# A change to a kernel

A Trainium2 kernel in raw Bass. Each change is traced through the code before it is run; then its result is given, and at the end why.

## The inputs

From the reference program:

~~~python
D_MODEL = 1024
BATCH = 1
SEQ = 512
DEPTH = 1
DEC_BATCH = 8
DEC_SEQ = 4
PAST_LEN = 4096
PAGE_SIZE = 128
W_MIX = 512
N_BRANCH = 4
RG_BLOCKS = 8
RG_BLOCK = W_MIX // RG_BLOCKS
RG_CONV = 4
RG_C = 8.0
CONF_CONV = 31
POOL_WINDOWS = (2, 4, 8, 16)
POOL_GROUPS = len(POOL_WINDOWS)
POOL_GW = W_MIX // POOL_GROUPS
POOL_BUF = max(POOL_WINDOWS) - 1
SC_CONV = 3
D_FF = -(-8 * D_MODEL // (3 * 256)) * 256
IN_COLS = 8 * W_MIX + N_BRANCH * D_MODEL
ALPHA = (2 * DEPTH) ** 0.25
BETA = (8 * DEPTH) ** -0.25
LN_EPS = 1e-5
kernel_name = "hybrid_rglru_conformer_pool_shortconv_decode_step"
~~~

The reference program's inputs, by name, type and shape:

~~~text
x_prompt: float32 [1, 512, 1024]
x_sample: float32 [8, 4, 1024]
state_rglru_h: float32 [1, 8, 512]
state_rglru_conv: float32 [1, 8, 3, 512]
state_conformer_conv: float32 [1, 8, 30, 512]
state_pool: float32 [1, 8, 15, 512]
state_shortconv: float32 [1, 8, 2, 512]
w_in: float32 [1, 1024, 8192]
rg_conv_w: float32 [1, 4, 512]
rg_conv_b: float32 [1, 512]
rg_w_a: float32 [1, 8, 64, 64]
rg_b_a: float32 [1, 512]
rg_w_x: float32 [1, 8, 64, 64]
rg_b_x: float32 [1, 512]
rg_lambda: float32 [1, 512]
cf_conv_w: float32 [1, 31, 512]
cf_conv_b: float32 [1, 512]
cf_ln_g: float32 [1, 512]
cf_ln_b: float32 [1, 512]
pool_w: float32 [1, 4, 128, 128]
pool_scale: float32 [1, 512]
sc_conv_w: float32 [1, 3, 512]
w_branch: float32 [1, 4, 512, 1024]
w_out: float32 [1, 1024, 1024]
ln1_g: float32 [1, 1024]
ln1_b: float32 [1, 1024]
w_ff_gate: float32 [1, 1024, 2816]
w_ff_up: float32 [1, 1024, 2816]
w_ff_down: float32 [1, 2816, 1024]
ln2_g: float32 [1, 1024]
ln2_b: float32 [1, 1024]
~~~

## The kernel

This version passes the check below. Parts that the changes do not touch are left out, as marked.

~~~python
from contextlib import ExitStack
import concourse.bass as bass
from concourse import mybir
F32 = mybir.dt.float32
F32R = mybir.dt.float32r
ALU = mybir.AluOpType
ACT = mybir.ActivationFunctionType
ds = bass.ds
P = 128
D = 1024
W = 512
SEQ = 512
B, T = 8, 4
NT = SEQ + B * T
HALF = NT // 2
FF = 2816
KD, KW, KF = D // P, W // P, FF // P
RING = 4
RG_TAPS, CF_TAPS, SC_TAPS, POOL_BUF = 4, 31, 3, 15
ALPHA = 2.0 ** 0.25
EPS = 1e-5
A_X, A_GATE, B_VAL, B_GATE, C_IN, D_B, D_C, D_H = range(8)
# ... lines 23 to 25 left out
U_MIX = KW * 8
U_OUT = U_MIX + 4 * 2 * KD
# ... lines 28 to 31 left out
M_CONV, M_SC, M_H = 0, B * (RG_TAPS - 1), B * (RG_TAPS - 1) + B * (SC_TAPS - 1)
V_RGW = M_H + B
V_RGB, V_BA, V_BX, V_LAM = V_RGW + 4, V_RGW + 5, V_RGW + 6, V_RGW + 7
V_CFW = V_RGW + 8
V_CFB = V_CFW + CF_TAPS
# ... lines 37 to 43 stand in the diff
        self.start = 0
    def link(self, ins):
        ins.then_inc(self.sem, 1)
        self.local += 1
        return self.base + self.local
    def after(self, value):
        self.eng.wait_ge(self.sem, value)
    def enter(self, i, per):
        self.start += self.local if isinstance(self.base, int) else 0
        self.base, self.local, self.per = i * per + self.start, 0, per
    def leave(self, count):
        assert self.local == self.per, (self.local, self.per)
        self.start += self.per * count
        self.base, self.local = self.start, 0
    def flush(self):
        self.start += self.local
        self.base, self.local = self.start, 0
def build(nc, i_, o_):
    with ExitStack() as ctx:
        def sem(name):
            return ctx.enter_context(nc.semaphore(name))
        CH = NT * 4
        base = (nc.sbuf_base + 63) // 64 * 64
        top = [base]
        def take(nbytes):
            at = top[0]
# ... lines 70 to 73 left out
        def at(name, shape, dt, offset):
            name_of[0] = name
            return nc.alloc_sbuf_tensor_at(name, shape, dt, offset=offset)
        def new(name, shape, dt):
            n = 4
            for s in shape[1:]:
                n *= s
            name_of[0] = name
            return at(name, shape, dt, take(n))
# ... lines 83 to 88 left out
        at_s = take(4 * CH)
        ident = new("ident", [P, P], F32)
        ones = new("ones", [P, P], F32)
        miscT = new("miscT", [P, KW, M_ROWS], F32)
        at_v = top[0]
        confT = new("confT", [P, KW, B * 30], F32)
# ... lines 95 to 101 stand in the diff
        bn_rs = new("bn_rs", [P, SEQ // P + 1, 2], F32)
        h_last = new("h_last", [P, KW, 1 + B], F32)
        at_r = top[0]
        merged = at("merged", [P, KD, NT], F32, at_f)
        S = [at(f"scr{j}", [P, NT], F32, at_s + j * CH) for j in range(4)]
        y = [new(f"y{j}", [P, 2 * KW, NT], F32R) for j in range(3)]
        xc = new("xc", [P, KW, NT], F32)
        agate = new("agate", [P, KW, NT], F32)
        bconv = new("bconv", [P, KW, NT], F32)
        sm_hi = new("sm_hi", [P, 12, P], F32R)
        sm_lo = new("sm_lo", [P, 12, P], F32R)
        at_sig = take(2 * CH)
        at_u = take(5 * CH)
        at_st = at_u + 4 * 400
# ... lines 116 to 118 left out
        st_sc = at("st_sc", [16, P], F32, at_st + 4 * 8 * P)
        sig = [at(f"sig{j}", [P, NT], F32, at_sig + j * CH) for j in range(2)]
        sq_th = at("sq_th", [P, KW, NT], F32, at_u)
        pool_t = at("pool_t", [P, KW, NT], F32, at_u)
        bsq = at("bsq", [P, KW, NT], F32, at_s)
        at_sm = at_r + 6 * KW * CH + 3 * KW * CH
# ... lines 125 to 136 stand in the diff
        assert at_r + 2 * KF * CH <= nc.sbuf_usable_end
        NTILE = SEQ // P
        r_tok = at("r_tok", [P, NTILE, D], F32, at_f)
        at_t = at_r + 2 * KF * CH
        rs_tok = at("rs_tok", [B * T, D], F32, at_t)
        g_row = at("g_row", [P, D], F32, at_t + 4 * D)
# ... lines 143 to 153 left out
        PAD_A, PAD_B, PAD_C, PAD_D = RG_TAPS - 1, CF_TAPS - 1, POOL_BUF, SC_TAPS - 1
        t2 = [at_f]
        def pad(name, n, dt=F32):
            off = t2[0]
            t2[0] += (4 * n + 31) // 32 * 32
            assert t2[0] <= at_s + 4 * CH, name
            return at(name, [P, n], dt, off)
        def padded(w):
            return w + SEQ + B * (w + T)
        ax_pad = pad("ax_pad", padded(PAD_A))
        glu_pad = pad("glu_pad", padded(PAD_B))
# ... lines 165 to 171 stand in the diff
            return main[:, 2 * s:2 * s + 2, 0:HALF]
        def aslot(s):
            return aux[:, 2 * s:2 * s + 2, 0:HALF]
        def halves(ap):
            return ap.rearrange("p (h n) -> p h n", h=2)
        def steps(ap):
            return ap.rearrange("p (b t) -> p b t", b=B)
        def pr(buf, w, first, n=SEQ):
            return buf[:, first:first + n]
        def sa(buf, w, first, n=T, b0=0, b1=B):
            return steps(buf[:, w + SEQ:w + SEQ + B * (w + T)])[:, b0:b1, first:first + n]
# ... lines 183 to 186 left out
        sm_hi_ready, sm_lo_ready = sem("sm_hi_ready"), sem("sm_lo_ready")
        consts = sem("consts")
# ... lines 189 to 196 left out
        tile_out = [sem("tile_out0"), sem("tile_out1")]
        glu_made, db_used, cin_used, ax_used = map(
            sem, ("glu_made", "db_used", "cin_used", "ax_used"))
# ... lines 200 to 210 stand in the diff
            sem, ("bsq_ready", "bvar_ready", "bstd_ready", "bnorm_ready", "bsig_ready"))
        merged_ready = sem("merged_ready")
        r_ready, rsq_ready, stat_done = sem("r_ready"), sem("rsq_ready"), sem("stat_done")
# ... lines 214 to 238 left out
        def _(sp):
            nc.disable_value_cache = True
            def unit(u, s, src):
                if not (isinstance(u, int) and u < RING):
                    sp.wait_ge(w_lo_ready, u - (RING - 1))
                sp.dma_start(raw[s][:, 0:src.shape[1], :], src).then_inc(raw_landed[s], 16)
# ... lines 245 to 288 left out
            for dst, name in ((g_row, "ln2_g"), (b_row, "ln2_b")):
                sp.dma_start(dst[:, :], i_[name].to_broadcast([P, D])).then_inc(row_vecs, 16)
# ... lines 291 to 298 left out
            for n, (rdy, cnt, dst, src) in enumerate((
# ... lines 300 to 303 left out
                sp.dma_start(dst, src).then_inc(stored, 16)
            sp.wait_ge(stored, 16 * 7)
            sp.wait_ge(tails_stored, 1 + 9 * 16 * KW)
            nc.disable_value_cache = False
        @block.gpsimd
        def _(pool):
            pool.memset(ident[:, :], 0.0).then_inc(consts, 1)
            pool.wait_ge(consts, 1)
            pool.affine_select(out=ident[:, :], in_=ident[:, :], compare_op=ALU.not_equal, fill=1.0,
                               base=0, pattern=[[-1, P]], channel_multiplier=1).then_inc(ident_ready, 1)
            pool.memset(sm_raw[:, :, :], 0.0).then_inc(sm_zeroed, 1)
            pool.memset(ones[:, :], 1.0).then_inc(consts, 1)
            pool.memset(glu_pad[:, 0:PAD_B], 0.0).then_inc(glu_made, 1)
            pool.memset(dch_pad[:, 0:PAD_D], 0.0)
            pool.memset(cin_pad[:, 0:PAD_C], 0.0).then_inc(cin_used, 1)
# ... lines 319 to 331 stand in the diff
            def lo(u, s, n):
                pool.wait_ge(w_hi_ready, u + 1)
                pool.tensor_tensor(w_lo[s][:, 0:n, :], raw[s][:, 0:n, :], w_hi[s][:, 0:n, :].bitcast(F32),
                                   ALU.subtract).then_inc(w_lo_ready, 1)
            with pool.Fori(0, 1) as i:
                for u in range(RING):
                    lo(i * RING + u, u, 8)
# ... lines 339 to 348 stand in the diff
                for u in range(RING):
                    lo(i * RING + (U_OUT + u), u, 8)
            for k in range(KD):
                pool.wait_ge(x1_hi_ready, k + 1)
                pool.tensor_tensor(x_lo[:, k, :], merged[:, k, :], x_hi[:, k, :].bitcast(F32),
                                   ALU.subtract).then_inc(x1_lo_ready, 1)
# ... lines 355 to 357 left out
            with pool.Fori(0, KD // 4) as i:
                for j in range(12):
                    lo(i * 12 + (U_DOWN + j), j % RING, DOWN_SPLIT[j % 3])
            pool.wait_ge(row_vecs, 32)
            pool.wait_ge(row_normed, 1)
            pool.tensor_tensor(r_tok[:, 3, :], r_tok[:, 3, :], g_row[:, :], ALU.mult).then_inc(pool_rows, 1)
            pool.wait_ge(pool_rows, 1)
# ... lines 365 to 371 stand in the diff
            def u_quot(u, s):
                return (u - s) * (16 // RING) + 16
            small = ((misc_tok[M_CONV:M_SC, :], rows3(i_["state_rglru_conv"])),
# ... lines 375 to 393 left out
            for dst, src in small:
                act.dma_start(dst, src).then_inc(small_landed, 16)
            for k in range(KD):
                act.wait_ge(turned, k + 1)
                bank = (main, aux)[k // 4]
                act.activation(x_hi[:, k, 0:SEQ], bank[:, k % 4, :], ACT.Copy).then_inc(x_hi_ready, 1)
            act.wait_ge(turned, KD + 1)
            act.activation(x_hi[:, :, SEQ:NT], main[:, 0, 0:256].rearrange("p (k n) -> p k n", k=KD),
                           ACT.Copy).then_inc(x_hi_ready, 1)
            hi(0, 0)
            for g in range(2):
                act.wait_ge(turned, KD + 3 + g)
                act.activation(confT[:, 2 * g:2 * g + 2, :],
                               main[:, 2 + g, 0:480].rearrange("p (c n) -> p c n", c=2), ACT.Copy)\
                   .then_inc(conf_ready if g == 0 else tile_out[1], 1)
# ... lines 409 to 414 left out
            act.activation(spv[:, 1, :], spv[:, 0, :], ACT.Exp).then_inc(z_ready, 1)
            act.wait_ge(sm_landed, 5 * 16)
            act.activation(sm_hi[:, :, :], sm_raw[:, :, :], ACT.Copy).then_inc(sm_hi_ready, 1)
            def in_tile(idx, c):
# ... lines 419 to 422 left out
                out_sem = tile_out[idx % 2]
                if kind == B_VAL:
                    act.wait_ge(glu_made, c + 1)
                    act.activation(halves(b_val[:, :]), ps, ACT.Copy).then_inc(out_sem, 1)
                elif kind == B_GATE:
                    act.activation(halves(b_sig[:, :]), ps, ACT.Sigmoid).then_inc(out_sem, 1)
                elif kind == D_C:
                    act.activation(halves(d_c[:, :]), ps, ACT.Copy).then_inc(out_sem, 1)
                elif kind == D_B:
                    act.wait_ge(db_used, c + 1)
                    act.activation(halves(d_b[:, :]), ps, ACT.Copy).then_inc(out_sem, 1)
                elif kind in (C_IN, A_X):
                    buf, w, used = ((cin_pad, PAD_C, cin_used) if kind == C_IN
                                    else (ax_pad, PAD_A, ax_used))
                    act.wait_ge(used, c + 1)
                    act.wait_ge(tails_taken, c + 1)
                    a, b = ps[:, 0, :], ps[:, 1, :]
                    act.activation(buf[:, w:w + HALF], a, ACT.Copy)
                    act.activation(buf[:, w + HALF:w + SEQ], b[:, 0:SEQ - HALF], ACT.Copy)
                    act.activation(sa(buf, w, w), steps(b[:, SEQ - HALF:HALF]), ACT.Copy)\
                       .then_inc(out_sem, 1)
                elif kind == A_GATE:
                    act.activation(halves(agate[:, c, :]), ps, ACT.Copy).then_inc(out_sem, 1)
                hi(u + RING, idx % RING)
            def pack_tails(c):
                act.wait_ge(ax_used, c + 2)
                for (buf, w, n0, n1) in ((glu_pad, PAD_B, 0, 240), (cin_pad, PAD_C, 240, 360),
                                         (ax_pad, PAD_A, 360, 384), (dch_pad, PAD_D, 384, 400)):
                    ins = act.activation(steps(packed[:, n0:n1]), sa(buf, w, T, w), ACT.Copy)
                ins.then_inc(rows_packed, 1)
            def store_tails(c):
                act.wait_ge(tails_taken, c + 2)
                act.wait_ge(tails_stored, c * (9 * 16) + 1)
# ... lines 456 to 458 left out
                act.activation(st_sc[:, :], aux[0:16, 2, P:2 * P], ACT.Copy).then_inc(tails_out, 1)
                act.wait_ge(tails_out, c + 2)
                cols = ds(c * P, P)
                for dst, r0, r1, src in (
# ... lines 463 to 468 left out
                    act.dma_start(rows3(o_[dst])[r0:r1, cols], src).then_inc(tails_stored, 16)
# ... lines 470 to 480 left out
            def gate(u, s, mm):
                act.wait_ge(unit_done, u + 1)
                act.activation(halves(sig[mm][:, :]), slot(0), ACT.Sigmoid).then_inc(tile_out[0], 1)
                hi(u + RING, s)
# ... lines 485 to 537 stand in the diff
            def residual_squares(m, n0=0):
                act.wait_ge(r_ready, n0 + m + 1)
                if n0 + m >= 2:
                    act.wait_ge(stat_done, n0 + m - 1)
                act.activation(S[m % 2][:, :], merged[:, m, :], ACT.Square).then_inc(rsq_ready, 1)
            def layer_norm_tail(j):
                act.wait_ge(var_ready, j + 1)
                act.activation(S[3][:, :], S[3][:, :], ACT.Sqrt).then_inc(std_ready, 1)
                for k in range(KD):
                    act.wait_ge(norm_ready, j * KD + k + 1)
                    act.activation(merged[:, k, :], merged[:, k, :], ACT.Identity,
                                   scale=lnT[:, 16 * j + k:16 * j + k + 1],
                                   bias=lnT[:, 16 * j + 8 + k:16 * j + 9 + k]).then_inc(affine_ready, 1)
                    if j == 0:
                        act.wait_ge(affine_ready, k + 1)
                        act.activation(x_hi[:, k, :], merged[:, k, :], ACT.Copy).then_inc(x1_hi_ready, 1)
# ... lines 554 to 557 left out
            with act.Fori(0, KF // 2) as i:
                for mm in range(2):
                    u = i * 4 + (U_FF + 2 * mm)
                    act.wait_ge(unit_done, u + 1)
                    act.activation(halves(S[mm][:, :]), slot(0), ACT.Silu).then_inc(tile_out[0], 1)
                    hi(u + RING, 2 * mm)
                    used(u + 1, 2 * mm + 1)
                    act.wait_ge(tile_out[1], i * 2 + (U_FF // 2 + mm + 2))
                    act.activation(h_hi[:, i * 2 + mm, :], S[2 + mm][:, :], ACT.Copy).then_inc(hid_hi_ready, 1)
# ... lines 567 to 581 left out
            act.activation(bn_rs[:, :, 0:1], bn_mv[:, :, 1:2], ACT.Sqrt, bias=EPS).then_inc(bn_std, 1)
# ... lines 583 to 589 left out
        def _(pe):
            def passes(ps, pairs, last):
                n = len(pairs)
                for k, (wh, wl, xh, xl) in enumerate(pairs):
                    for j, (w, x) in enumerate(((wl, xh), (wh, xl), (wh, xh))):
                        for h in range(2):
                            mm = pe.matmul(ps[:, h, :], w, x[:, h * HALF:(h + 1) * HALF],
                                           start=(k == 0 and j == 0), stop=(last and k == n - 1 and j == 2))
                return mm
# ... lines 599 to 649 left out
            pe.transpose(aux[:, 1, 0:P], ident[:, :], ident[:, :]).then_inc(tails_taken, 1)
            x_in = [(x_hi[:, k, :], x_lo[:, k, :]) for k in range(KD)]
            def in_tile(idx, c):
                pe.wait_ge(tile_out[idx % 2], c * 4 + (idx // 2 + 1))
                unit(c * 8 + idx, idx % RING, x_in, idx % 2)
            def turn_tails(c):
                pe.wait_ge(ax_used, c + 2)
# ... lines 657 to 664 left out
                pe.transpose(aux[0:16, 2, P:2 * P], packed[:, 384:400], ident[:, :])\
                  .then_inc(tails_taken, 1)
            for idx in range(2):
                in_tile(idx, 0)
            with pe.Fori(0, KW - 1) as c:
                for idx in range(2, 8):
                    in_tile(idx, c)
                for idx in range(2):
                    in_tile(idx, c + 1)
# ... lines 674 to 680 stand in the diff
                    pe.wait_ge(tile_out[0], t2_)
# ... lines 682 to 713 stand in the diff
                        mm = pe.transpose(aux[0:1 + B, 0, c * P:c * P + P], h_last[:, c, :], ident[:, :])
# ... lines 715 to 722 stand in the diff
                for s, src in ((0, merged[:, m, :]), (1, S[m % 2][:, :])):
                    for h in range(2):
                        mm = pe.matmul(aslot(s)[:, h, :], ones[:, :], src[:, h * HALF:(h + 1) * HALF],
                                       start=(m == 0), stop=(m == KD - 1))
                mm.then_inc(stat_done, 1)
            xs = [(Y_C[:, k, :], Y_A[:, k, :]) for k in range(KD)]
            for m in range(KD):
                u = U_OUT + m
                pe.wait_ge(tile_out[m % 2], u // 2 + 1)
# ... lines 732 to 735 left out
            pe.wait_ge(tile_out[0], U_FF // 2 + 1)
            unit(U_FF, 0, x_in, 0, ready=x1_lo_ready)
            pe.wait_ge(tile_out[1], U_FF // 2 + 1)
            unit(U_FF + 1, 1, x_in, 1)
            with pe.Fori(0, KF // 2 - 1) as i:
                for j in range(2):
                    t2_ = i * 2 + (U_FF // 2 + 2 + j)
                    pe.wait_ge(tile_out[0], t2_)
                    unit(i * 4 + (U_FF + 2 + 2 * j), (2 + 2 * j) % RING, x_in, 0)
                    pe.wait_ge(tile_out[1], t2_)
                    unit(i * 4 + (U_FF + 3 + 2 * j), (3 + 2 * j) % RING, x_in, 1)
            pe.wait_ge(tile_out[0], U_DOWN // 2)
            unit(U_DOWN - 2, 2, x_in, 0)
            pe.wait_ge(tile_out[1], U_DOWN // 2)
            unit(U_DOWN - 1, 3, x_in, 1)
            def turn_rows(m):
# ... lines 752 to 757 left out
                pe.transpose(aux[0:B * T, 2 + m % 2, 0:P], r[:, SEQ:NT], ident[:, :]).then_inc(rows_turned, 1)
            pe.wait_ge(hid_lo_ready, KF - 1)
            for m in range(KD):
                pe.wait_ge(tile_out[m % 2], U_DOWN // 2 + m // 2 + 1)
# ... lines 762 to 773 left out
        def _(ve):
            ch = Chain(ve, dve)
# ... lines 776 to 778 left out
            for k in range(KD):
                ve.wait_ge(x_hi_ready, k + 1)
                bank = (main, aux)[k // 4]
                ve.tensor_tensor(x_lo[:, k, 0:SEQ], bank[:, k % 4, :], x_hi[:, k, 0:SEQ].bitcast(F32),
                                 ALU.subtract).then_inc(x_lo_ready, 1)
            ve.wait_ge(x_hi_ready, KD + 1)
            ve.tensor_tensor(x_lo[:, :, SEQ:NT], main[:, 0, 0:256].rearrange("p (k n) -> p k n", k=KD),
                             x_hi[:, :, SEQ:NT].bitcast(F32), ALU.subtract).then_inc(x_lo_ready, 1)
# ... lines 787 to 789 left out
            ve.tensor_copy(lnT[:, :], main[:, 1, KW * M_ROWS:KW * M_ROWS + 32]).then_inc(tile_out[0], 1)
# ... lines 791 to 793 left out
            ve.tensor_tensor(spv[:, 0, :], lam, spv[:, 2, :], ALU.min).then_inc(lam_ready, 1)
# ... lines 795 to 810 left out
            ve.wait_ge(db_used, 1)
            def filter_taps(taps, src, w, out, out_s, weight, bias, state):
                for t in taps:
                    pin, sin = pr(src, w, t), sa(src, w, t)
                    if t == 0:
                        if bias is None:
                            state[0] = link(ve.tensor_scalar(out, pin, weight(0), None, ALU.mult))
                            state[1] = link(ve.tensor_scalar(out_s, sin, weight(0), None, ALU.mult))
                        else:
                            state[0] = link(ve.tensor_scalar(out, pin, weight(0), bias, ALU.mult, ALU.add))
                            state[1] = link(ve.tensor_scalar(out_s, sin, weight(0), bias, ALU.mult, ALU.add))
                    else:
                        after(state[0])
                        state[0] = link(ve.scalar_tensor_tensor(out, pin, weight(t), out, ALU.mult, ALU.add))
                        after(state[1])
                        state[1] = link(ve.scalar_tensor_tensor(out_s, sin, weight(t), out_s,
                                                                ALU.mult, ALU.add))
            def split(src, hi_ap, lo_ap):
                after(link(ve.tensor_copy(hi_ap, src)))
                return ve.tensor_tensor(lo_ap, src, hi_ap.bitcast(F32), ALU.subtract)
            with ve.Fori(0, KW) as c:
                ch.enter(c, PER_IN)
                ve.wait_ge(tails_taken, c + 1)
                link(ve.tensor_copy(sa(glu_pad, PAD_B, 0, PAD_B), steps(confT[:, c, :])))
                ve.wait_ge(tile_out[1], c * 4 + 2)
                ve.wait_ge(tile_out[0], c * 4 + 2)
# ... lines 837 to 846 left out
                ve.wait_ge(tile_out[0], c * 4 + 3)
                ve.wait_ge(unit_done, c * 8 + 4)
                dh = slot(1)
                link(ve.tensor_tensor(dch_pad[:, PAD_D:PAD_D + HALF], dh[:, 0, :], d_c[:, 0:HALF], ALU.mult))
                link(ve.tensor_tensor(dch_pad[:, PAD_D + HALF:PAD_D + SEQ], dh[:, 1, 0:SEQ - HALF],
                                      d_c[:, HALF:SEQ], ALU.mult))
                ve.tensor_tensor(sa(dch_pad, PAD_D, PAD_D), steps(dh[:, 1, SEQ - HALF:HALF]),
# ... lines 854 to 905 stand in the diff
                            lambda t: vec(c, V_RGW + t), vec(c, V_RGB), st_a)
                after(st_a[1])
                after(link(ve.tensor_copy(Y_A[:, c, :], xc[:, c, :])))
                ve.tensor_tensor(Y_A[:, c + KW, :], xc[:, c, :], Y_A[:, c, :].bitcast(F32), ALU.subtract)\
                  .then_inc(ax_used, 1)
# ... lines 911 to 913 left out
            def product(q, i, mm):
                u = i * 4 + (U_MIX + 16 * q + 2 * mm)
                ve.wait_ge(tile_out[0], i * 2 + ((U_MIX + 16 * q) // 2 + mm + 2))
                ve.wait_ge(unit_done, u + 2)
                m = i * 2 + mm
                if q == 0:
                    ve.tensor_tensor(halves(merged[:, m, :]), slot(1), halves(sig[mm][:, :]), ALU.mult)\
                      .then_inc(tile_out[1], 1)
                    return
                ve.tensor_tensor(halves(prod[:, :]), slot(1), halves(sig[mm][:, :]), ALU.mult)\
                  .then_inc(tile_out[1], 1)
                ve.wait_ge(tile_out[1], i * 2 + ((U_MIX + 16 * q) // 2 + mm + 2))
                v = link(ve.tensor_tensor(merged[:, m, :], merged[:, m, :], prod[:, :], ALU.add))
                after(v)
                if q == 3:
                    split(merged[:, m, :], Y_C[:, m, :], Y_A[:, m, :]).then_inc(merged_ready, 1)
            def recurrence(c):
                s_d, s_a, s_b, s_x = S
# ... lines 932 to 940 left out
                after(link(ve.tensor_tensor(s_x[:, 0:B], a0, miscT[:, c, M_H:M_H + B], ALU.mult)))
                link(ve.tensor_tensor(b0, b0, s_x[:, 0:B], ALU.add))
                after(link(ve.tensor_scalar(a0, a0, 0.0, None, ALU.mult)))
                after(link(ve.tensor_tensor_scan(s_x[:, :], s_a[:, :], s_b[:, :], 0.0, ALU.mult, ALU.add)))
                link(ve.tensor_copy(h_last[:, c, 0:1], s_x[:, SEQ - 1:SEQ]))
                link(ve.tensor_copy(h_last[:, c, 1:1 + B],
                                    steps(s_x[:, SEQ:NT])[:, :, T - 1:T].rearrange("p b o -> p (b o)")))
                after(link(ve.tensor_tensor(s_b[:, :], s_x[:, :], agate[:, c, :], ALU.mult)))
                split(s_b[:, :], Y_A[:, c, :], Y_A[:, c + KW, :]).then_inc(ya_ready, 1)
                ve.wait_ge(ya_ready, c + 1)
            def statistics(n, mean, var, prod2, sem_out):
                link(ve.tensor_scalar(halves(mean[:, :]), aslot(0), 1.0 / n, None, ALU.mult))
                after(ch.base + ch.local)
                after(link(ve.tensor_tensor(prod2[:, :], mean[:, :], mean[:, :], ALU.mult)))
# ... lines 955 to 968 stand in the diff
                    ve.wait_ge(bstd_ready, 1)
                    after(link(ve.reciprocal(b_std[:, :], b_std[:, :])))
                ch.flush()
                with ve.Fori(0, KD // 2) as i:
                    ch.enter(i, (0, 2 + PER_REC, 2 + PER_B, 4)[q])
# ... lines 974 to 980 left out
                    if q == 1:
                        ve.wait_ge(sqrt_ready, 1)
                        recurrence(i)
                    product(q, i, 1)
                    if q == 2:
                        ve.wait_ge(bsig_ready, i + 1)
                        after(link(ve.tensor_tensor(bconv[:, i, :], S[2][:, :], S[3][:, :], ALU.mult)))
                        split(bconv[:, i, :], Y_D[:, i, :], Y_D[:, i + KW, :]).then_inc(yb_ready, 1)
                ch.leave(KD // 2)
            def residual(m, u_done, t_val, n0, out):
                ve.wait_ge(unit_done, u_done)
                ve.scalar_tensor_tensor(halves(S[2][:, :]), halves(x_lo[:, m, :].bitcast(F32)), ALPHA,
                                        slot(m % 2), ALU.mult, ALU.add).then_inc(tile_out[m % 2], 1)
                ve.wait_ge(tile_out[m % 2], t_val)
                ve.scalar_tensor_tensor(out, x_hi[:, m, :].bitcast(F32), ALPHA, S[2][:, :],
                                        ALU.mult, ALU.add).then_inc(r_ready, 1)
# ... lines 997 to 1011 left out
            with ve.Fori(0, KF // 2) as i:
                for mm in range(2):
                    f = i * 2 + mm
                    ve.wait_ge(tile_out[0], i * 2 + (U_FF // 2 + mm + 2))
                    ve.wait_ge(unit_done, i * 4 + (U_FF + 2 * mm + 2))
                    ve.tensor_tensor(halves(S[2 + mm][:, :]), slot(1), halves(S[mm][:, :]), ALU.mult)\
                      .then_inc(tile_out[1], 1)
                    ve.wait_ge(tile_out[1], i * 2 + (U_FF // 2 + mm + 2))
# ... lines 1020 to 1047 left out
            for n, j in enumerate((0, 1, 2, 4)):
                q = P if j < NTILE else B * T
                t = r_tok[:, j, :] if j < NTILE else rs_tok[:, :]
                ve.wait_ge(row_normed, n + 2)
# ... lines 1052 to 1058 stand in the diff
        "state_shortconv", "w_in", "rg_conv_w", "rg_conv_b", "rg_w_a", "rg_b_a", "rg_w_x", "rg_b_x",
        "rg_lambda", "cf_conv_w", "cf_conv_b", "cf_ln_g", "cf_ln_b", "pool_w", "pool_scale", "sc_conv_w",
        "w_branch", "w_out", "ln1_g", "ln1_b", "w_ff_gate", "w_ff_up", "w_ff_down", "ln2_g", "ln2_b"]
_OUTS = [("y_prompt", (1, SEQ, D)), ("y_sample", (B, T, D)),
# ... lines 1063 to 1081 left out
~~~

## The check

Each version is built for the chip and then run in the instruction-level simulator with its race detector on. The run must end, and the outputs must be finite and agree with the reference within bounds. A version can fail by a data race, a semaphore race, a deadlock, NaN or inf, wrong values, a read of memory that it has not written, or a refusal by the build. The simulator fills memory that was never written with NaN and refuses most reads of bytes that still belong to an earlier tile. The race detector takes semaphore waits and drains, with what follows from them, as order. Queue order serves between TensorE's matmuls and transposes, except in the row-tile case below; on another engine it does not order a compute instruction's write after an earlier compute instruction's read, whatever the distance. It also counts as data races, when nothing orders them, two engines on one PSUM bank and 32-partition quadrant, reads included; two matmuls from different row tiles of one tiling mode into one bank and quadrant; and two Pool instructions in which different Q7 cores both read or both write the same 16 partitions, the cores being counted from each operand's start partition. A wait on an engine's compute instruction covers its earlier compute instructions. Most reads of SBUF or PSUM bytes last written under another tensor's name are refused, padding included.

## Change 1, to the kernel above

~~~diff
--- before.py
+++ after.py
@@ -37,7 +37,7 @@
 V_CFG, V_CFLB, V_PSC = V_CFB + 1, V_CFB + 2, V_CFB + 3
 V_SCW = V_CFB + 4
 M_ROWS = V_SCW + SC_TAPS
-CONF_TAPS_1, CONF_TAPS_2 = 14, 26
+CONF_TAPS_1, CONF_TAPS_2 = 16, 28
 class Chain:
     def __init__(self, eng, sem):
         self.eng, self.sem, self.base, self.local = eng, sem, 0, 0
@@ -95,7 +95,6 @@
         poolT = new("poolT", [P, KW, B * POOL_BUF], F32)
         lnT = new("lnT", [P, 32], F32)
         inv_count = new("inv_count", [P, KW, POOL_BUF], F32)
-        widen = new("widen", [P, KW, 4], F32)
         spv = new("spv", [P, 8, KW], F32)
         bn = new("bn", [P, SEQ // P + 1, KD, 6], F32)
         bn_mv = new("bn_mv", [P, SEQ // P + 1, 2], F32)
@@ -125,12 +124,11 @@
         b_mean, b_std, b_tmp = (at(n, [P, NT], F32, at_sm + j * CH)
                                 for j, n in enumerate(("b_mean", "b_std", "b_tmp")))
         packed = at("packed", [P, 400], F32, at_u)
-        rgate = at("rgate", [P, NT], F32, at_u + 4 * CH)
         prod = at("prod", [P, NT], F32, at_sm + 3 * CH)
         Y_D, Y_C, Y_A = y
         at_y = at_r
-        th = at("th", [P, KW, NT], F32, at_y)
-        igate = at("igate", [P, KW, NT], F32, at_y + KW * CH)
+        th = at("th", [P, KW, NT], F32, at_y + 4 * KW * CH)
+        igate = at("igate", [P, KW, NT], F32, at_y + 5 * KW * CH)
         h_rows = at("h_rows", [1 + B, W], F32, at_u + 4 * CH)
         h_hi = at("h_hi", [P, KF, NT], F32R, at_r)
         h_lo = at("h_lo", [P, KF, NT], F32R, at_r + KF * CH)
@@ -165,7 +163,10 @@
         cin_pad = pad("cin_pad", padded(PAD_C))
         dch_pad = pad("dch_pad", padded(PAD_D))
         b_val, b_sig, d_b, d_c = (pad(n, NT) for n in ("b_val", "b_sig", "d_b", "d_c"))
-        acc = [pad(f"acc{j}", padded(PAD_C)) for j in range(2)]
+        acc = pad("acc", NT)
+        win = [pad("win0", padded(PAD_C)),
+               at("win1", [P, padded(PAD_C)], F32, at_st + 4 * 9 * P)]
+        assert at_st + 4 * 9 * P + 4 * padded(PAD_C) <= at_u + 5 * CH
         main = ctx.enter_context(nc.psum_tensor("main", [P, 4, 512], F32))
         aux = ctx.enter_context(nc.psum_tensor("aux", [P, 4, 512], F32))
         def slot(s):
@@ -200,11 +201,12 @@
         tails_taken, tails_out, tails_stored = sem("tails_taken"), sem("tails_out"), sem("tails_stored")
         rows_packed = sem("rows_packed")
         dve = sem("dve_steps")
-        act_own = sem("act_steps")
         yd_ready = sem("yd_ready")
         side_done, side_out = sem("side_done"), sem("side_out")
         yc_ready, sqrt_ready = sem("yc_ready"), sem("sqrt_ready")
-        yc_split = sem("yc_split")
+        yc_split, yc_made = sem("yc_split"), sem("yc_made")
+        pool_own = sem("pool_steps")
+        bsq_summed, th_ready = sem("bsq_summed"), sem("th_ready")
         ya_ready, yb_ready = sem("ya_ready"), sem("yb_ready")
         h_turned, h_copied = sem("h_turned"), sem("h_copied")
         bsq_ready, bvar_ready, bstd_ready, bnorm_ready, bsig_ready = map(
@@ -319,13 +321,8 @@
             pool.memset(ax_pad[:, 0:PAD_A], 0.0).then_inc(ax_used, 1)
             pool.memset(st_s[:, :], 0.0).then_inc(tails_stored, 1)
             pool.memset(bn_mv[:, :, :], 1.0).then_inc(bn_zero, 1)
-            pool.memset(widen[:, :, :], 0.0).then_inc(consts, 1)
-            pool.wait_ge(consts, 3)
             for c in range(KW):
                 window = 2 << c
-                for j in range(c):
-                    pool.memset(widen[:, c, j:j + 1], 1.0)
-                pool.memset(widen[:, c, 3:4], 1.0 / window)
                 for t in range(POOL_BUF):
                     pool.memset(inv_count[:, c, t:t + 1], 1.0 / min(window, t + 1))
             pool.memset(d_b[:, 0:1], 0.0).then_inc(db_used, 1)
@@ -339,10 +336,63 @@
             pool.wait_ge(sm_hi_ready, 1)
             pool.tensor_tensor(sm_lo[:, :, :], sm_raw[:, :, :], sm_hi[:, :, :].bitcast(F32),
                                ALU.subtract).then_inc(sm_lo_ready, 1)
-            with pool.Fori(1, U_MIX // RING) as i:
+            own = Chain(pool, pool_own)
+            link, after = own.link, own.after
+            n = SEQ + PAD_C
+            def parts(buf):
+                return buf[:, 0:n], sa(buf, PAD_C, 0, PAD_C + T)
+            def window_step(c, step):
+                if step == 0:
+                    pool.wait_ge(tails_taken, c + 1)
+                    after(link(pool.tensor_copy(sa(cin_pad, PAD_C, 0, PAD_C), steps(poolT[:, c, :]))))
+                    pool.wait_ge(tile_out[1], c * 4 + 4)
+                sh, lost = 1 << step, (2 << step) - 1
+                src = cin_pad if step == 0 else win[(step - 1) % 2]
+                (d0, d1), (s0, s1) = parts(win[step % 2]), parts(src)
+                link(pool.tensor_tensor(d0[:, lost:n], s0[:, lost:n], s0[:, lost - sh:n - sh], ALU.add))
+                m_ = PAD_C + T
+                after(link(pool.tensor_tensor(d1[:, :, lost:m_], s1[:, :, lost:m_], s1[:, :, lost - sh:m_ - sh],
+                                              ALU.add)))
+            def window_mean(c):
+                w, m = win[c % 2], win[(c + 1) % 2]
+                by = 1.0 / (2 << c)
+                link(pool.tensor_scalar(m[:, POOL_BUF:SEQ], w[:, PAD_C + POOL_BUF:PAD_C + SEQ], by, None,
+                                        ALU.mult))
+                link(pool.tensor_scalar(steps(m[:, SEQ:NT]), sa(w, PAD_C, PAD_C), by, None, ALU.mult))
+                after(link(pool.tensor_tensor(m[:, 0:POOL_BUF], w[:, PAD_C:2 * PAD_C], inv_count[:, c, :],
+                                              ALU.mult)))
+                link(pool.tensor_tensor(m[:, 0:SEQ], m[:, 0:SEQ], cin_pad[:, PAD_C:PAD_C + SEQ], ALU.subtract))
+                pool.tensor_tensor(steps(m[:, SEQ:NT]), steps(m[:, SEQ:NT]), sa(cin_pad, PAD_C, PAD_C),
+                                   ALU.subtract).then_inc(cin_used, 1)
+                pool.wait_ge(cin_used, c + 2)
+                after(link(pool.tensor_copy(Y_C[:, c, :], m[:, 0:NT])))
+                pool.tensor_tensor(Y_C[:, c + KW, :], m[:, 0:NT], Y_C[:, c, :].bitcast(F32), ALU.subtract)\
+                    .then_inc(yc_made, 1)
+                pool.wait_ge(yc_made, c + 1)
+            for c in range(KW):
+                for j in range(8):
+                    u = RING + 8 * c + j
+                    lo(u, u % RING, 8 if u < U_MIX else (8, KW)[u % 2])
+                    if j == 5:
+                        window_step(c, 0)
+                        if c >= 1:
+                            window_step(c, 1)
+                    if j == 6:
+                        for step in range(2, c + 1):
+                            window_step(c, step)
+                    if j == 7:
+                        window_mean(c)
+            with pool.Fori(1, 16 // RING) as i:
                 for u in range(RING):
-                    lo(i * RING + u, u, 8)
-            with pool.Fori(0, (U_OUT - U_MIX) // RING) as i:
+                    lo(i * RING + (U_MIX + u), u, (8, KW)[u % 2])
+            pool.wait_ge(bsq_ready, 1)
+            after(link(pool.tensor_tensor(bsq[:, 0, :], bsq[:, 0, :], bsq[:, 1, :], ALU.add)))
+            link(pool.tensor_tensor(bsq[:, 0, :], bsq[:, 0, :], bsq[:, 2, :], ALU.add))
+            after(link(pool.tensor_tensor(bsq[:, 1, :], bconv[:, 0, :], bconv[:, 1, :], ALU.add)))
+            link(pool.tensor_tensor(bsq[:, 0, :], bsq[:, 0, :], bsq[:, 3, :], ALU.add))
+            after(link(pool.tensor_tensor(bsq[:, 1, :], bsq[:, 1, :], bconv[:, 2, :], ALU.add)))
+            pool.tensor_tensor(bsq[:, 1, :], bsq[:, 1, :], bconv[:, 3, :], ALU.add).then_inc(bsq_summed, 1)
+            with pool.Fori(16 // RING, (U_OUT - U_MIX) // RING) as i:
                 for u in range(RING):
                     lo(i * RING + (U_MIX + u), u, (8, KW)[u % 2])
             with pool.Fori(0, KD // RING) as i:
@@ -365,7 +415,6 @@
             pool.tensor_tensor(r_tok[:, 3, :], r_tok[:, 3, :], b_row[:, :], ALU.add).then_inc(pool_rows, 1)
         @block.scalar
         def _(act):
-            own = Chain(act, act_own)
             def hi(u, s):
                 act.wait_ge(raw_landed[s], (u // RING) * 16 + 16 if isinstance(u, int) else u_quot(u, s))
                 act.activation(w_hi[s][:, :, :], raw[s][:, :, :], ACT.Copy).then_inc(w_hi_ready, 1)
@@ -485,53 +534,59 @@
             def used(u, s):
                 act.wait_ge(unit_done, u + 1)
                 hi(u + RING, s)
-            def pairs(q, i, tails=False):
+            def side(j):
+                if j < KW:
+                    act.wait_ge(side_done, j + 1)
+                    act.activation(halves(pool_t[:, j, :]), aslot(j % 2), ACT.Copy,
+                                   scale=miscT[:, j, V_PSC:V_PSC + 1]).then_inc(side_out, 1)
+                    act.wait_ge(side_out, j + 1)
+                    act.activation(Y_C[:, j, :], pool_t[:, j, :], ACT.Copy).then_inc(yc_ready, 1)
+                elif j % 2:
+                    c = (j - KW) // 2
+                    act.wait_ge(side_done, j + 1)
+                    for s, dst, b in ((0, th, V_BA), (1, igate, V_BX)):
+                        act.activation(halves(dst[:, c, :]), aslot(s), ACT.Sigmoid,
+                                       bias=miscT[:, c, b:b + 1]).then_inc(side_out, 1)
+            def pairs(q, i, tails=False, jobs=False):
                 u = i * 4 + (U_MIX + 16 * q)
                 gate(u, 0, 0)
                 if tails:
                     pack_tails(KW - 1)
+                if jobs:
+                    side(4 * (i - 1))
                 used(u + 1, 1)
+                if jobs:
+                    side(4 * (i - 1) + 1)
                 if tails:
                     store_tails(KW - 1)
+                    act.wait_ge(tile_out[1], U_MIX // 2 + 2)
+                    act.activation(bsq[:, :, :], bconv[:, :, :], ACT.Square).then_inc(bsq_ready, 1)
                 if q == 2:
                     act.wait_ge(bnorm_ready, i + 1)
                     act.activation(S[3][:, :], S[2][:, :], ACT.Sigmoid).then_inc(bsig_ready, 1)
                 gate(u + 2, 2, 1)
+                if jobs:
+                    side(4 * (i - 1) + 2)
                 used(u + 3, 3)
-            for q in range(4):
-                if q == 0:
-                    pairs(0, 0, tails=True)
-                with act.Fori(1 if q == 0 else 0, KD // 2) as i:
+                if jobs:
+                    side(4 * (i - 1) + 3)
+            pairs(0, 0, tails=True)
+            act.wait_ge(tails_stored, 1 + 9 * 16 * KW)
+            for i in range(1, KD // 2):
+                pairs(0, i, jobs=True)
+            act.wait_ge(side_out, 3 * KW)
+            for c in range(KW):
+                act.activation(th[:, c, :], th[:, c, :], ACT.Tanh, scale=spv[:, 7, c:c + 1])\
+                   .then_inc(th_ready, 1)
+            act.wait_ge(th_ready, KW)
+            act.wait_ge(yc_split, KW)
+            act.activation(sq_th[:, :, :], th[:, :, :], ACT.Sqrt, bias=1e-30)
+            act.activation(agate[:, :, :], agate[:, :, :], ACT.Gelu_apprx_tanh).then_inc(sqrt_ready, 1)
+            act.wait_ge(bvar_ready, 1)
+            act.activation(b_std[:, :], b_std[:, :], ACT.Sqrt).then_inc(bstd_ready, 1)
+            for q in range(1, 4):
+                with act.Fori(0, KD // 2) as i:
                     pairs(q, i)
-                if q == 0:
-                    act.wait_ge(tails_stored, 1 + 9 * 16 * KW)
-                    act.wait_ge(tile_out[1], (U_MIX + 16) // 2 + 1)
-                    act.activation(bsq[:, :, :], bconv[:, :, :], ACT.Square).then_inc(bsq_ready, 1)
-                    for c in range(KW):
-                        act.wait_ge(side_done, c + 1)
-                        act.activation(halves(pool_t[:, c, :]), aslot(c % 2), ACT.Copy,
-                                       scale=miscT[:, c, V_PSC:V_PSC + 1]).then_inc(side_out, 1)
-                        act.wait_ge(side_out, c + 1)
-                        act.activation(Y_C[:, c, :], pool_t[:, c, :], ACT.Copy).then_inc(yc_ready, 1)
-                    for c in range(KW):
-                        act.wait_ge(side_done, KW + 2 * c + 1)
-                        if c:
-                            act.wait_ge(act_own, c)
-                        act.activation(halves(rgate[:, :]), aslot(0), ACT.Sigmoid,
-                                       bias=miscT[:, c, V_BA:V_BA + 1]).then_inc(side_out, 1)
-                        act.wait_ge(side_done, KW + 2 * c + 2)
-                        act.activation(halves(igate[:, c, :]), aslot(1), ACT.Sigmoid,
-                                       bias=miscT[:, c, V_BX:V_BX + 1]).then_inc(side_out, 1)
-                        act.wait_ge(side_out, KW + 2 * c + 1)
-                        own.link(act.activation(th[:, c, :], rgate[:, :], ACT.Tanh,
-                                                scale=spv[:, 7, c:c + 1]))
-                    act.wait_ge(act_own, KW)
-                    act.wait_ge(yc_split, KW)
-                    act.activation(sq_th[:, :, :], th[:, :, :], ACT.Sqrt, bias=1e-30)
-                    act.activation(agate[:, :, :], agate[:, :, :], ACT.Gelu_apprx_tanh)\
-                       .then_inc(sqrt_ready, 1)
-                    act.wait_ge(bvar_ready, 1)
-                    act.activation(b_std[:, :], b_std[:, :], ACT.Sqrt).then_inc(bstd_ready, 1)
                 if q == 2:
                     act.wait_ge(h_turned, 1)
                     act.activation(h_rows[:, :], aux[0:1 + B, 0, :], ACT.Copy).then_inc(h_copied, 1)
@@ -674,7 +729,21 @@
                 turn_tails(c)
             for idx in range(2, 8):
                 in_tile(idx, KW - 1)
-            def pairs(q, i, xs, branch_ready, tails=False):
+            def side(j):
+                if j == 0:
+                    pe.wait_ge(sm_lo_ready, 1)
+                if j < KW:
+                    c, t, src = j, 2 * KW + j, Y_C
+                    pe.wait_ge(yc_made, c + 1)
+                else:
+                    c = (j - KW) // 2
+                    t, src = ((j - KW) % 2) * KW + c, Y_A
+                    pe.wait_ge(ax_used, c + 2)
+                if j >= 2:
+                    pe.wait_ge(side_out, j - 1)
+                passes(aslot(j % 2), [(sm_hi[:, t, :], sm_lo[:, t, :], src[:, c, :], src[:, KW + c, :])],
+                       True).then_inc(side_done, 1)
+            def pairs(q, i, xs, branch_ready, tails=False, jobs=False):
                 for mm_ in range(2):
                     u = i * 4 + (U_MIX + 16 * q + 2 * mm_)
                     t2_ = i * 2 + ((U_MIX + 16 * q) // 2 + mm_ + 1)
@@ -682,32 +751,23 @@
                     unit(u, 2 * mm_, x_in, 0)
                     if tails and mm_ == 0:
                         turn_tails(KW - 1)
+                    if jobs:
+                        side(4 * (i - 1) + 2 * mm_)
                     pe.wait_ge(tile_out[1], t2_)
                     pe.wait_ge(branch_ready, KW)
                     unit(u + 1, 2 * mm_ + 1, xs, 1)
+                    if jobs:
+                        side(4 * (i - 1) + 2 * mm_ + 1)
             for q in range(4):
                 yq = (Y_D, Y_C, Y_A, Y_D)[q]
                 xs = [(yq[:, k, :], yq[:, KW + k, :]) for k in range(KW)]
                 if q == 1:
-                    pe.wait_ge(sm_lo_ready, 1)
-                    for j in range(3 * KW):
-                        if j < KW:
-                            c, t, src = j, 2 * KW + j, Y_C
-                        else:
-                            c = (j - KW) // 2
-                            t, src = ((j - KW) % 2) * KW + c, Y_A
-                        if j >= 2:
-                            pe.wait_ge(side_out, j - 1)
-                        passes(aslot(j % 2), [(sm_hi[:, t, :], sm_lo[:, t, :], src[:, c, :],
-                                               src[:, KW + c, :])], True).then_inc(side_done, 1)
-                    pe.wait_ge(bsq_ready, 1)
-                    for s, src in ((0, bconv), (1, bsq)):
+                    pe.wait_ge(bsq_summed, 1)
+                    for s, src in ((0, bsq[:, 1, :]), (1, bsq[:, 0, :])):
                         pe.wait_ge(side_out, 3 * KW - 1 + s)
-                        for c in range(KW):
-                            for h in range(2):
-                                mm = pe.matmul(aslot(s)[:, h, :], ones[:, :],
-                                               src[:, c, h * HALF:(h + 1) * HALF],
-                                               start=(c == 0), stop=(c == KW - 1))
+                        for h in range(2):
+                            mm = pe.matmul(aslot(s)[:, h, :], ones[:, :], src[:, h * HALF:(h + 1) * HALF],
+                                           start=True, stop=True)
                         mm.then_inc(side_done, 1)
                 if q == 3:
                     for c in range(KW):
@@ -715,8 +775,10 @@
                     mm.then_inc(h_turned, 1)
                 branch_ready = (yd_ready, yc_split, ya_ready, yb_ready)[q]
                 if q == 0:
-                    pairs(0, 0, xs, branch_ready, tails=True)
-                with pe.Fori(1 if q == 0 else 0, KD // 2) as i:
+                    for i in range(KD // 2):
+                        pairs(0, i, xs, branch_ready, tails=(i == 0), jobs=(i > 0))
+                    continue
+                with pe.Fori(0, KD // 2) as i:
                     pairs(q, i, xs, branch_ready)
             def sums(m, n0):
                 pe.wait_ge(rsq_ready, n0 + m + 1)
@@ -854,52 +916,17 @@
                                  steps(d_c[:, SEQ:NT]), ALU.mult).then_inc(tile_out[1], 1)
                 ve.wait_ge(tile_out[1], c * 4 + 3)
                 st_d = [None, None]
-                filter_taps(range(SC_TAPS), dch_pad, PAD_D, acc[0][:, 0:SEQ], steps(acc[0][:, SEQ:NT]),
+                filter_taps(range(SC_TAPS), dch_pad, PAD_D, acc[:, 0:SEQ], steps(acc[:, SEQ:NT]),
                             lambda t: vec(c, V_SCW + t), None, st_d)
                 ve.wait_ge(tile_out[0], c * 4 + 4)
                 after(st_d[1])
-                ve.tensor_tensor(acc[1][:, 0:NT], acc[0][:, 0:NT], d_b[:, :], ALU.mult).then_inc(db_used, 1)
+                ve.tensor_tensor(acc[:, :], acc[:, :], d_b[:, :], ALU.mult).then_inc(db_used, 1)
                 ve.wait_ge(db_used, c + 2)
-                split(acc[1][:, 0:NT], Y_D[:, c, :], Y_D[:, c + KW, :]).then_inc(yd_ready, 1)
+                split(acc[:, :], Y_D[:, c, :], Y_D[:, c + KW, :]).then_inc(yd_ready, 1)
                 filter_taps(range(CONF_TAPS_1, CONF_TAPS_2), *conv_b)
-                link(ve.tensor_copy(sa(cin_pad, PAD_C, 0, PAD_C), steps(poolT[:, c, :])))
-                ve.wait_ge(tile_out[1], c * 4 + 4)
-                n = SEQ + PAD_C
-                ve.wait_ge(yd_ready, c + 1)
-                src = (cin_pad[:, 0:n], sa(cin_pad, PAD_C, 0, PAD_C + T))
-                after(ch.base + ch.local)
-                lost = 0
-                for step in range(4):
-                    dst_buf = acc[step % 2]
-                    dst = (dst_buf[:, 0:n], sa(dst_buf, PAD_C, 0, PAD_C + T))
-                    sh = 1 << step
-                    lost += sh
-                    for part in range(2):
-                        if part == 0:
-                            o, a, b_ = (dst[0][:, lost:n], src[0][:, lost:n], src[0][:, lost - sh:n - sh])
-                        else:
-                            m_ = PAD_C + T
-                            o, a, b_ = (dst[1][:, :, lost:m_], src[1][:, :, lost:m_],
-                                        src[1][:, :, lost - sh:m_ - sh])
-                        by = 1.0 if step == 0 else widen[:, c, step - 1:step]
-                        v = link(ve.scalar_tensor_tensor(o, b_, by, a, ALU.mult, ALU.add))
-                    after(v)
-                    src = dst
-                win = acc[1]
-                m0 = acc[0]
-                link(ve.scalar_tensor_tensor(m0[:, 0:SEQ], win[:, PAD_C:PAD_C + SEQ], widen[:, c, 3:4],
-                                             cin_pad[:, PAD_C:PAD_C + SEQ], ALU.mult, ALU.subtract))
-                v = link(ve.scalar_tensor_tensor(steps(m0[:, SEQ:NT]), sa(win, PAD_C, PAD_C), widen[:, c, 3:4],
-                                                 sa(cin_pad, PAD_C, PAD_C), ALU.mult, ALU.subtract))
-                after(v)
-                after(link(ve.tensor_tensor(m0[:, 0:POOL_BUF], win[:, PAD_C:2 * PAD_C], inv_count[:, c, :],
-                                            ALU.mult)))
-                ve.tensor_tensor(m0[:, 0:POOL_BUF], m0[:, 0:POOL_BUF], cin_pad[:, PAD_C:2 * PAD_C],
-                                 ALU.subtract).then_inc(cin_used, 1)
-                ve.wait_ge(cin_used, c + 2)
-                after(link(split(m0[:, 0:NT], Y_C[:, c, :], Y_C[:, c + KW, :])))
                 link(ve.tensor_copy(sa(ax_pad, PAD_A, 0, PAD_A), steps(miscT[:, c, M_CONV:M_SC])))
                 ve.wait_ge(tile_out[0], c * 4 + 5)
+                ve.wait_ge(yd_ready, c + 1)
                 after(ch.base + ch.local)
                 st_a = [None, None]
                 filter_taps(range(RG_TAPS), ax_pad, PAD_A, xc[:, c, 0:SEQ], steps(xc[:, c, SEQ:NT]),
@@ -955,14 +982,18 @@
                 after(link(ve.scalar_tensor_tensor(halves(var[:, :]), aslot(1), 1.0 / n, halves(prod2[:, :]),
                                                    ALU.mult, ALU.subtract)))
                 ve.tensor_scalar(var[:, :], var[:, :], 0.0, EPS, ALU.max, ALU.add).then_inc(sem_out, 1)
-            for q in range(4):
-                if q == 0:
-                    ve.wait_ge(tails_taken, KW + 1)
-                if q == 1:
+            ve.wait_ge(tails_taken, KW + 1)
+            ve.wait_ge(yc_made, KW)
+            for i in range(KD // 2):
+                for mm in range(2):
+                    product(0, i, mm)
+                if i == 1:
                     for c in range(KW):
                         ve.wait_ge(yc_ready, c + 1)
                         ve.tensor_tensor(Y_C[:, c + KW, :], pool_t[:, c, :], Y_C[:, c, :].bitcast(F32),
                                          ALU.subtract).then_inc(yc_split, 1)
+            for q in range(1, 4):
+                if q == 1:
                     ve.wait_ge(side_done, 3 * KW + 2)
                     statistics(W, b_mean, b_std, b_tmp, bvar_ready)
                 if q == 2:
@@ -1052,7 +1083,7 @@
                 after(link(ve.tensor_tensor(t, t, g_row[0:q, :], ALU.mult)))
                 ve.tensor_tensor(t, t, b_row[0:q, :], ALU.add).then_inc(rows_ready, 1)
 N_SMALL = 21
-PER_IN = 98
+PER_IN = 84
 PER_REC = 14
 PER_B = 4
 _INS = ["x_prompt", "x_sample", "state_rglru_h", "state_rglru_conv", "state_conformer_conv", "state_pool",
~~~

### Trace

1. Hunks in order.
 - CONF_TAPS become 16 and 28.
 - `widen` and `rgate` go; `th` and `igate` move to at_y+4·KW·CH and +5·KW·CH, the bytes of Y_A.
 - `acc` becomes one [P, NT] pad; `win0` is a pad and `win1` sits at at_st+4608.
 - Semaphores: `act_own` goes; `yc_made`, `pool_own`, `bsq_summed` and `th_ready` come.
 - Pool loses the `widen` memsets. It gains the pooling windows (state copy into `cin_pad`, sums, mean, Y_C split) between `lo` calls, and the `bsq` sums.
 - ACT: side jobs run inside q = 0; Square moves to the first pair; Tanh runs in place on `th`.
 - PE: side jobs run inside q = 0; the statistics become one matmul per half.
 - DVE: the pooling block goes, `acc` is used in place, the Y_C split follows i = 1, and PER_IN falls from 98 to 84.

2. PER_IN. The removed links are one state copy, eight window steps, two means, one `inv_count` product and one for the Y_C split, which is 13. The second link on that split adds one: `after(link(split(...)))` carries the inner hi-copy link plus an outer link. The count is 1+8+2+1+2 = 14, and 98−14 = 84, which agrees.

3. Space. CH = 2176. Pads: 2304+3264+2720+2272+4·2176 = 19264, `acc` to 21440, `win0` to 24160. The former two wide `acc` pads took more. `win1` starts at at_u+1600+4608 = 6208 and ends at 8924, under 10880, as the new assert says.

4. Does `pool_t` overwrite a live `win1`? `pool_t[:, 2]` covers 4352..6528, so it meets `win1`. ACT writes it after side_done 3, and PE asked only for yc_made 3. However, PE ran unit 38 first; that needs Pool's `lo(38)`, which Pool issues after `pool.wait_ge(yc_made, 4)`. Ordered.

5. Does `bsq` (at_s) overwrite `acc` or `win0` too early? ACT waits tile_out[1] ≥ 18. The count is 1 + 16 from the tiles = 17, and the 18th is DVE's product(0,0,0), issued after `ve.wait_ge(yc_made, KW)`. Pool and DVE are finished with those bytes.

6. `th` over Y_A: for channel c the sigmoids wait side_done j+1 with j = 5, 7, 9, 11, so both PE reads of Y_A[:, c] and Y_A[:, KW+c] are done. side_out reaches 4+8 = 12 = 3·KW before Tanh. PE's j ≥ 2 waits on j−1 free the right slot each time (j = 6 needs 5, the `th` read of slot 0). aux bank 2, read in store_tails(3), is free because PE's unit 36 waits tile_out[0] ≥ 19, raised by gate(34) after it.

7. Window arithmetic: c = 0 uses step 0 only and ends in win0; c = 3 uses steps 0 to 3 and ends in win1 with lost = 15. Reads start at lost−sh, the previous lost, and the mean reads from 15 on. `m` is the other buffer, free after the last `after`. `inv_count` is written by Pool before its db_used increment; ACT waits that at D_B (idx 4) before C_IN (idx 5), whose tile_out[1] Pool awaits. The Pool sums of `bsq` have a wait before each dependent step. All operands are SBUF, as Pool requires.

8. The moved writer: Pool now does `pool.tensor_copy(sa(cin_pad, PAD_C, 0, PAD_C), ...)`, positions 0..14 of each sample row. Other readers? ACT's `pack_tails(c)` reads `sa(buf, w, T, w)` with w = 15, positions 4..18. Positions 4..14 are the copied state. Its only wait is `act.wait_ge(ax_used, c + 2)`, an increment by DVE. Formerly DVE made the copy itself, earlier on the same queue, so ax_used covered it.

9. Does anything order Pool's copy before that read? For c = 3, Pool's order is lo(32) at j = 4, lo(33) at j = 5, then the copy, then lo(34). ACT runs `gate(32)`, then `pack_tails(3)`.
 - gate(32) waits unit_done 33, so PE needed lo(32) only.
 - gate's `hi(36)` waits raw_landed[0]; SP issued unit 36 after w_lo_ready ≥ 36−3 = 33, which is lo(32).
 - `used(33)`, which would imply lo(33), comes after the pack; lo(33) itself still precedes the copy.
 - The fifth ax_used, made by DVE, needs A_X at unit 30 and tile_out[0] ≥ 17; in the printed loop its waits are on DVE's own chain, tails_taken, tile_out, unit_done, yd_ready and db_used, none raised by the copy or later Pool work. Lines 837 to 846 are hidden, but belong to the earlier gating stage.
 - Pool's `tails_taken` wait orders the previous pack before this copy, the other direction.
 Nothing orders it: the copy bumps pool_own, on which only Pool waits, and the next Pool signals are lo(34), lo(35) and cin_used, none awaited by ACT before this pack.

10. Middle and first trips. For c = 0, the copy follows lo(9). PE turns the tails straight after units 8 and 9, so the ACT pack (its call line is left out) cannot come after unit 10's tile without a cycle. hi(13) implies w_lo_ready ≥ 10, lo(9), still before the copy. c = 1 and 2 repeat this eight units on. C_IN's `cin_used` wait c+1 covers only window c−1.

11. Deadlock and build. Pool at step 0 of c needs turn_tails(c−1), which needs units up to 8c+1, already served by lo(8c+9). yc_made 4 needs hi(35), issued at in_tile unit 31. No cycle appears. `consts` now totals 2 rather than 3.

12. Forecast: the most certain fault is the unordered pair on `cin_pad` positions 4..14, Pool's state copy against ACT's `pack_tails` read. It exists by wait order on every run, whether or not the copy happens to finish in time, so the race detector should name it. Other moved buffers close.

Verdict before the run: it fails with a data race (chance of passing: 7 in 100).

### Result

The version failed with a data race.

~~~text
RaceCondition: Single-core race (core 0)
READ(cin_pad_120) without proper synchronization with prior op WRITE(cin_pad_120) which is Pool instruction #89, but this READ is only synchronized with Pool instructions through #87.
Prior Instruction I-1019 :  PL TensorCopy wait:S[tails_taken]>=1 out=[dt.float32@cin_pad_120_set+527:[[679, 128], [19, 8], [1, 15]]] in=[dt.float32@poolT_67_set:[[480, 128], [1, 120]]]  update:S[pool_steps]++1
Current Instruction I-1502 : ACT Activation out=[dt.float32@packed_100_set+240:[[400, 128], [1, 120]]] in=[dt.float32@cin_pad_120_set+531:[[679, 128], [19, 8], [1, 15]], 0, 1, 0] func=ActivationFunctionType.Copy 
~~~

## Trying a fix

Steps 8 to 10 found it. The prior write is I-1019, Pool #89: the state copy behind `S[tails_taken]>=1`, so `c = 0`. I-1502 is `pack_tails`, synchronized only through #87. A repair must make ACT await that copy; its own semaphore avoids waiting for the later window.

~~~diff
--- before.py
+++ after.py
@@ -206,5 +206,5 @@
         yc_ready, sqrt_ready = sem("yc_ready"), sem("sqrt_ready")
         yc_split, yc_made = sem("yc_split"), sem("yc_made")
-        pool_own = sem("pool_steps")
+        pool_own, state_copied = sem("pool_steps"), sem("state_copied")
         bsq_summed, th_ready = sem("bsq_summed"), sem("th_ready")
         ya_ready, yb_ready = sem("ya_ready"), sem("yb_ready")
@@ -345,5 +345,7 @@
                 if step == 0:
                     pool.wait_ge(tails_taken, c + 1)
-                    after(link(pool.tensor_copy(sa(cin_pad, PAD_C, 0, PAD_C), steps(poolT[:, c, :]))))
+                    pool.tensor_copy(sa(cin_pad, PAD_C, 0, PAD_C), steps(poolT[:, c, :]))\
+                        .then_inc(state_copied, 1)
+                    pool.wait_ge(state_copied, c + 1)
                     pool.wait_ge(tile_out[1], c * 4 + 4)
                 sh, lost = 1 << step, (2 << step) - 1
@@ -496,4 +498,5 @@
             def pack_tails(c):
                 act.wait_ge(ax_used, c + 2)
+                act.wait_ge(state_copied, c + 1)
                 for (buf, w, n0, n1) in ((glu_pad, PAD_B, 0, 240), (cin_pad, PAD_C, 240, 360),
                                          (ax_pad, PAD_A, 360, 384), (dch_pad, PAD_D, 384, 400)):
~~~

Each copy raises `state_copied` once, so `c + 1` names the copy of the same trip, and Pool's own wait orders successive increments. The copy follows `lo(8c + 9)`, whose `hi` ACT issues at tile 5, before the A_X tile that `ax_used` already requires; no cycle arises. `pool_own` loses one link, which `Chain` recounts itself. One semaphore more is small; the remaining risk is a later fault in the moved buffers that the race hid. Chance of passing: 77 in 100.

The patched version passed the check.

The run confirms that ordering `pack_tails` after Pool's copy closes the race and that the added semaphore brings no deadlock; on a chip the patched version was not run. It cures the fault: ACT awaits the copy, and with it what Pool ran before, but not the window sums that follow. Given up is any overlap of the pack with that copy and with the `lo(8c + 9)` ahead of it, and one semaphore is spent; Pool's wait on the copy only changes semaphore. The link that `pool_own` loses is one on each trip, so four in all. All of change 1 stays.

## Why change 1 failed

Before the change, DVE made the state copy ahead of its `ax_used` increment, so ACT's wait on `ax_used` covered it. The deciding rule, that a wait on an engine's compute instruction covers its earlier compute instructions, comes from the check. A copy in Pool's queue is covered only if some chain of waits before the pack reaches it, and the message shows that none did.

The Trainium skill's page "Trainium Architecture — The Big Picture" says engines run in parallel and synchronise only through semaphores, so a chip could pack bytes from before the copy into an output; this was not run on a chip.

The trace in hindsight. The forecast was right. Steps 8 and 9 decided it: the moved writer, and the missing Pool wait before the pack. The race reported is on the first trip, which step 10 covers. That step's placing of the c = 0 pack rested on a call line left out; the message confirms a race there. The result settles for that trip whether the copy is ordered by any unseen wait: it is not. For c = 3, which step 9 traces, the race rests on the printed code, since the message names the first trip alone. The doubts closed in steps 4 to 7, and step 11's remark on `consts`, raised no complaint in the patched version, which keeps those lines apart from the copy's own wait and increment.

To carry over. When a write moves from one engine to another, list every other access to those bytes. Except where queue order serves between TensorE's matmuls and transposes, check that a chain of waits or drains leads from the moved write, or, for a compute write, from a later compute instruction of its new engine, to each access that must follow it, and to the write from each access that must come before it, or, for a compute access, from a later compute instruction of that access's engine.
